# A change to a kernel

A Trainium2 kernel in Tile. Each change is traced through the code before it is run; then its result is given, and at the end why.

## The inputs

From the reference program:

~~~python
D_MODEL = 1024
BATCH = 1
SEQ = 512
DEPTH = 2
N_MIXERS = 2
N_META = 16
EXPAND = 2
E_POOL = EXPAND * D_MODEL
POOL_WINDOWS = (2, 4, 8, 16)
N_POOL_GROUPS = len(POOL_WINDOWS)
POOL_GROUP_DIM = E_POOL // N_POOL_GROUPS
E_HGRN = EXPAND * D_MODEL
HGRN_HEAD_DIM = 128
N_HGRN_HEADS = E_HGRN // HGRN_HEAD_DIM
CHUNK = 64
PAD_FRONT = (-N_META) % CHUNK
N_POOL_LAYERS = (DEPTH + 1) // 2
N_HGRN_LAYERS = DEPTH // 2
EPS = 1e-6
N_Q_HEADS = 8
N_KV_HEADS = 2
HEAD_DIM = 64
ATTN_WIDTH = N_Q_HEADS * HEAD_DIM
KV_WIDTH = N_KV_HEADS * HEAD_DIM
WINDOW = 128
ATTN_BLOCK = 128
GMLP_GROUPS = 4
GMLP_GROUP_DIM = 128
GMLP_WIDTH = GMLP_GROUPS * GMLP_GROUP_DIM
CHUNK_2 = 128
SPLITS = (ATTN_WIDTH, KV_WIDTH, KV_WIDTH, ATTN_WIDTH,
          GMLP_WIDTH, GMLP_WIDTH, GMLP_WIDTH, D_MODEL, D_MODEL)
IN_WIDTH = sum(SPLITS)
ALPHA = (2 * DEPTH) ** 0.25
BETA = (8 * DEPTH) ** -0.25
LN_EPS = 1e-5
_drawn_inputs = setup_inputs
def setup_inputs(seed=0):
    out = dict(first_inputs(seed))
    for name, value in second_inputs(seed + 1).items():
        if name != "x":
            out[name + "_2"] = value
    return out
def setup_inputs(seed=0):
    import zlib
    import numpy as np
    out = dict(_drawn_inputs(seed))
    spreads = {}
    factors = {'b_in_2': 8.0,
     'attn_sinks_2': 200.0,
     'gmlp_ln_g_2': 53.878,
     'gmlp_ln_b_2': 50.789,
     'w_spatial_2': 3.029,
     'b_spatial_2': 53.983,
     'b_out_2': 2.807,
     'w_branch_attn_2': 4.01}
    for name, (base, spread) in spreads.items():
        noise = np.random.default_rng([zlib.crc32(name.encode()), seed]).standard_normal(out[name].shape)
        drawn = base * np.exp(spread * noise) if base else spread * noise
        out[name] = __import__('jax').numpy.asarray(drawn.astype(out[name].dtype))
    for name, factor in factors.items():
        out[name] = (out[name] * factor).astype(out[name].dtype)
    return out
~~~

## The kernel

This version passes the check below. Parts that the changes do not touch are left out, as marked.

~~~python
from contextlib import ExitStack
import concourse.bass as bass
import concourse.tile as tile
from concourse import mybir
from concourse._compat import with_exitstack
F32 = mybir.dt.float32
F32R = mybir.dt.float32r
AF = mybir.ActivationFunctionType
ALU = mybir.AluOpType
AX = mybir.AxisListType
P = 128
D = 1024
SEQ = 512
NM = 16
L = SEQ + NM
HL = L // 2
KD = D // P
SLOT = 544
ALPHA = 2.0 ** 0.5
WINDOWS = (2, 4, 8, 16)
GROUP = 3600
RAW = 4
P1_SLOTS = 32
P2_SLOTS = 18
QCH = 388
QBUFS = 4
P3_SLOTS = 9
ATT = 9
ATT_P = 12
ATT_O = 5
ATT_AT = "vg0"
WAITS = {"za": (1, 0), "u": (1, 0), "zg": (1, 1)}
COLS = 3
CONSTS = 8
FIN = (8, 8, 8, 10)
POOL_LOW = ()
POOL_SQ = 0
NORM = (1, 1)
TAIL = "p6 i6 g6 p7 i7 o4 g7 o5"
LEVELS = (1, 2, 4, 8, 16, 32, 64)
ORDER = [s for pr in range(6) for s in (f"p{pr}", f"i{pr}", f"g{pr}", f"o{pr - 2}")]
ORDER = [s for s in ORDER if "-" not in s]
ORDER += TAIL.split()
class Job:
    def __init__(self, gen, wait, rank):
        self.gen, self.wait, self.rank = gen, wait, rank
        self.until = 0
        self.done, self.val = False, None
class Unit:
    def __init__(self, key, kt, nf, dmas, perm=False):
        self.key, self.kt, self.nf, self.dmas, self.perm = key, kt, nf, dmas, perm
class Net:
    def __init__(self, ctx, tc, t):
        self.ctx, self.tc, self.nc, self.t = ctx, tc, tc.nc, t
        self.n = 0
        self.const = ctx.enter_context(tc.tile_pool(name="const", bufs=1))
        self.wp = ctx.enter_context(tc.tile_pool(name="wp", bufs=3))
        self.big = ctx.enter_context(tc.tile_pool(name="big", bufs=1))
        self.small = ctx.enter_context(tc.tile_pool(name="small", bufs=4))
        self.ps = ctx.enter_context(
            tc.tile_pool(name="ps", bufs=2, space=bass.MemoryType.PSUM)
# ... lines 62 to 66 left out
    def name(self, s):
        self.n += 1
        return f"{s}_{self.n}"
    def pj(self):
        return self.ps.tile([P, 2, 512], F32, tag="pj", name=self.name("pj"), bufs=2)
    def pi(self):
        return self.ps.tile([P, 512], F32, tag="pi", name=self.name("pi"), bufs=4)
    def slot(self, dt=F32):
        return self.sp.tile([P, self.slotn], dt, tag="s", name=self.name("s"))
    def col(self, n, dt=F32, tag="c"):
        return self.small.tile([P, 8], dt, tag=tag, name=self.name(tag))[:, :n]
    def cst(self, shape, dt=F32):
        n = self.name("cst")
        return self.const.tile(shape, dt, tag=n, name=n)
    def plan_units(self):
        t = self.t
        self.plan = []
        std = lambda key, src, kt, nf: self.plan.append(Unit(key, kt, nf, lambda h: [
            (lambda r: r, src[h * kt * 64:(h + 1) * kt * 64, :].rearrange("(k p) f -> p k f", p=P))
        ]))
        for g in range(4):
            win = t["pool_w_in"][0]
            for u in range(2):
                c = g * 512 + u * 256
                std(f"v{g}{u}", win[:, c:c + 256], KD, 256)
            if g:
                self.plan_out("pool", g - 1, std)
            for u in range(2):
                c = 2048 + g * 512 + u * 256
                std(f"g{g}{u}", win[:, c:c + 256], KD, 256)
            std(f"grp{g}", t["pool_w_grp"][0, g], 4, 512)
        self.plan_out("pool", 3, std)
        for what, pr in ORDER:
            for part in {"p": (1, 0), "i": (2,), "g": (3,), "o": ()}[what]:
                c = part * 2048 + int(pr) * 256
                std(f"h{pr}{part}", t["hgrn_w_in"][0][:, c:c + 256], KD, 256)
            if what == "o":
                self.plan_hout(int(pr), std)
        self.plan_hout(6, std)
        self.plan_hout(7, std)
        for l in range(2):
            W = t["w_in_2"][l]
            std(f"kv{l}", W[:, 512:768], KD, 256)
            def perm(key, src):
                for u in range(2):
                    def dmas(h, u=u):
                        r0 = slice(h * 512, (h + 1) * 512)
                        return [(
                            lambda r, g=g: r.rearrange("p k (g c) -> p k g c", g=2)[:, :, g, :],
                            src[r0, g * 256 + u * 128:g * 256 + (u + 1) * 128].rearrange(
                                "(k p) c -> p k c", p=P),
                        ) for g in range(2)]
                    self.plan.append(Unit(f"{key}{l}{u}", KD, 256, dmas, perm=True))
            perm("q", W[:, 0:512])
            for key, c0 in (("u", 1280), ("vg", 1792), ("za", 768), ("zg", 2304)):
# ... lines 122 to 124 left out
                for u in range(2):
                    std(f"{key}{l}{u}", W[:, c0 + u * 256:c0 + (u + 1) * 256], KD, 256)
            Wa, Wg = t["w_branch_attn_2"][l], t["w_branch_gmlp_2"][l]
            def gates(m):
                for key, c0 in (("ga", 2816), ("gg", 3840)):
                    std(f"{key}{l}{m}", W[:, c0 + m * 256:c0 + (m + 1) * 256], KD, 256)
            def branch(m):
                sl = slice(m * 256, (m + 1) * 256)
                def dmas(h, Wa=Wa, Wg=Wg):
                    if h == 1:
                        return [(lambda r: r, Wg[:, sl].rearrange("(k p) f -> p k f", p=P))]
                    return [
                        (lambda r, g=g: r[64 * g:64 * g + 64],
                         Wa[256 * g:256 * g + 256, sl].rearrange("(k p) f -> p k f", p=64))
                        for g in range(2)
                    ]
                self.plan.append(Unit(f"br{l}{m}", KD, 256, dmas))
            def out(half):
                for u in range(2):
                    std(f"o{l}{half}{u}",
                        t["w_out_2"][l, half * 512:(half + 1) * 512, u * 512:(u + 1) * 512], 4, 512)
# ... lines 146 to 158 left out
        self.loaded = 0
        self.raws, self.ready, self.lows = {}, {}, []
    def plan_out(self, key, g, std):
        src = self.t["pool_w_out"][0, g * 512:(g + 1) * 512]
        for u in range(2):
            std(f"po{g}{u}", src[:, u * 512:(u + 1) * 512], 4, 512)
    def plan_hout(self, pr, std):
        std(f"ho{pr}", self.t["hgrn_w_out"][0, pr * 256:(pr + 1) * 256, :], 2, 1024)
    def load_next(self):
        m, h = divmod(self.loaded, 2)
        if m >= len(self.plan):
            return
        self.loaded += 1
        d = self.plan[m]
        raw = self.wp.tile([P, 1024], F32, tag="raw", name=self.name("raw"), bufs=RAW)
        self.raws[m, h] = raw
        r3 = raw.rearrange("p (k f) -> p k f", f=d.nf)
        for sel, s in d.dmas(h):
            self.nc.sync.dma_start(sel(r3), s)
    def split_next(self):
        nc = self.nc
        m, h = divmod(self.halves, 2)
        if m >= len(self.plan):
            return
        self.halves += 1
        d = self.plan[m]
        if h == 0:
            self.ready[m] = (
                self.wp.tile([P, 2048], F32R, tag="hi", name=self.name("hi")),
                self.wp.tile([P, 2048], F32R, tag="lo", name=self.name("lo")),
            )
        raw = self.raws.pop((m, h))
        hi, lo = (a[:, h * 1024:(h + 1) * 1024] for a in self.ready[m])
        if d.perm:
            pieces = []
            for j in range(2):
                r = raw.rearrange("p (k g c) -> p k g c", k=4, g=2)[:, :, :, 64 * j:64 * j + 64]
                o = [a.rearrange("p (k j g c) -> p k j g c", k=4, j=2, g=2)[:, :, j] for a in (hi, lo)]
                pieces.append((r, *o))
        else:
            pieces = [(raw, hi, lo)]
        for r, a, b in pieces:
            nc.scalar.copy(a, r)
        eng = nc.gpsimd if d.key[:2] in POOL_LOW else nc.vector
        def lows():
            for r, a, b in pieces:
                eng.tensor_tensor(b, r, a.bitcast(F32), op=ALU.subtract)
            self.load_next()
            return
            yield
        self.lows.append(self.spawn(lows(), 0, 2))
    def unit(self, key, keep=0):
        m = self.cur
        self.ahead = 2 - keep
        d = self.plan[m]
        assert d.key == key, (d.key, key)
        self.cur += 1
        while self.halves < 2 * (m + 1):
            self.split_next()
        while self.lows and len(self.lows) > self.halves - 2 * (m + 1):
            self.get(self.lows.pop(0))
        hi, lo = self.ready.pop(m)
        return tuple(a.rearrange("p (k f) -> p k f", k=d.kt) for a in (hi, lo))
    def spawn(self, gen, wait=0, rank=1):
        job = Job(gen, wait, rank)
        i = len(self.sides)
        while i > 0 and self.sides[i - 1].rank > rank:
            i -= 1
        self.sides.insert(i, job)
        return job
    def evac(self, gen, wait=0):
        return self.spawn(gen, wait, 0)
    def step(self, job):
        if job.wait > 0:
            job.wait -= 1
            return
        if job.until > self.clock:
            return
        try:
            us = next(job.gen)
            job.until = self.clock + 1000 * us if us else 0
        except StopIteration as e:
            job.done, job.val = True, e.value
            self.sides.remove(job)
    def after(self, t0, us):
        return max(0.001, us - (self.clock - t0) / 1000)
    def get(self, job):
        job.wait = 0
        while not job.done:
            job.until = 0
            self.step(job)
        return job.val
    def tick(self):
        for job in list(self.sides):
            if not job.done:
                self.step(job)
        if self.halves < 2 * (self.cur + self.ahead):
            self.split_next()
    def mm(self, out, w, x, start, stop):
        n = 1
        for d in x.shape[1:]:
            n *= d
        m = 1
        for d in w.shape[1:]:
            m *= d
        self.clock += max(0.42 * n, 0.82 * m) if x.dtype == F32R else 2 * max(0.84 * n, 0.82 * m)
        self.nc.tensor.matmul(out, w, x, start=start, stop=stop)
    def tr(self, out, x, ident):
        self.clock += 107
        self.nc.tensor.transpose(out, x, ident)
    def mm3(self, outs, w, x, kt, f0, ks=None):
        cost = 3 * sum(max(128, c1 - c0) for _, c0, c1 in outs)
        step = max(1, round(GROUP / cost))
        if kt == 4:
            step = max(2, min(step, 4))
        for k in ks or range(kt):
            xh, xl = x(k)
            for n, (wt, xt) in enumerate(((w[0], xh), (w[0], xl), (w[1], xh))):
                for o, c0, c1 in outs:
                    self.mm(
                        o,
                        wt[:, k, f0:f0 + P],
                        xt[:, c0:c1],
                        start=(k == 0 and n == 0),
                        stop=(k == kt - 1 and n == 2),
# ... lines 284 to 286 left out
    def proj_full(self, w, x, kt, f0):
        p = self.pj()
        self.mm3([(p[:, 0, :HL], 0, HL), (p[:, 1, :HL], HL, L)], w, x, kt, f0)
        return p[:, :, :HL]
    def hl(self, hi, lo, src):
        self.nc.scalar.copy(hi, src)
        yield
        self.nc.vector.tensor_tensor(lo, src, hi.bitcast(F32), op=ALU.subtract)
        return hi, lo
    def rsqrt(self, y, x):
        n, m = x.shape[1], x.shape[0]
        self.nc.gpsimd.tensor_tensor(y, x, self.mhalf[:m, :n], op=ALU.pow)
    def columns(self, cols, rows):
        nc = self.nc
        total = sum(r.shape[0] if not isinstance(r, list) else r[0].shape[0] for r in rows)
        rt = self.slot()
        o = 0
        for r in rows:
            if isinstance(r, list):
                n = r[0].shape[0]
                c = 0
                for piece in r:
                    m = piece.shape[1]
                    nc.gpsimd.dma_start(rt[o:o + n, c:c + m], piece)
                    c += m
            else:
                n = r.shape[0]
                nc.gpsimd.dma_start(rt[o:o + n, :P], r)
            o += n
        for _ in range(COLS):
            yield
        p = self.pi()
        self.tr(p[:, :total], rt[:total, :P], self.ident[:total, :total])
        yield
        nc.vector.tensor_copy(cols, p[:, :total])
    def start(self):
        nc, t, sp = self.nc, self.t, self.sp
        xt = self.big.tile([P, 4, D], F32, tag="resB", name="xtok")
        x = t["x"][0].rearrange("(j p) d -> p j d", p=P)
        mt = sp.tile([P, D], F32, tag="mt", name="mt", bufs=1)
        self.ident = self.cst([P, P])
        self.rc = self.cst([P, 16])
        wb = sp.tile([P, D], F32, tag="wb", name="wb", bufs=1)
        wrow = sp.tile([1, D], F32, tag="wrow", name="wrow", bufs=1)
        nc.sync.dma_start(wrow, t["norm_w"][0:1, :])
        nc.sync.dma_start(xt[:, 0, :], x[:, 0, :])
        nc.sync.dma_start(mt[:NM], t["meta_tokens"])
        nc.sync.dma_start(xt[:, 1, :], x[:, 1, :])
        nc.gpsimd.dma_start(self.ident, t["ident"])
        nc.gpsimd.dma_start(self.rc, t["rc"])
        self.load_next()
        self.load_next()
        for j in range(2, 4):
            nc.sync.dma_start(xt[:, j, :], x[:, j, :])
        while self.loaded < RAW:
            self.load_next()
        self.ones = self.cst([P, P])
        nc.vector.memset(self.ones, 1.0)
        self.mhalf = self.cst([P, 8])
        nc.vector.memset(self.mhalf, -0.5)
        wps = []
        for h in range(2):
            p = self.pi()
            self.mm(
                p, self.ones[:1, :], wrow[:, h * 512:(h + 1) * 512], start=True, stop=True
            )
            wps.append(p)
        xhi, xlo = self.new_x(L)
        self.x = lambda k: (xhi[:, k, :], xlo[:, k, :])
        hT = self.hT = self.big.tile([P, KD, L], F32, tag="resA", name="hT")
        tiles = [(mt[:NM], NM, 0)] + [(xt[:, j, :], P, NM + j * P) for j in range(4)]
        cols = sp.tile([P, 16], F32, tag="st", name="st", bufs=1)
        rs = [cols[:, i:i + 1] for i in range(5)]
        def stats(i):
            src, m, _ = tiles[i]
            junk = self.pj().rearrange("p a b -> p (a b)")[:m]
            ss = cols[:, 8 + i:9 + i]
            nc.scalar.activation(junk, src, AF.Square, accum_out=ss[:m])
            nc.vector.tensor_scalar(
                ss[:m], ss[:m], 1.0 / D, 1e-6, op0=ALU.mult, op1=ALU.add
            )
            self.rsqrt(rs[i][:m], ss[:m])
        def turn(src, m):
            ps = []
            for h in range(2):
                p = self.pi()
                for k in range(4):
                    c = (h * 4 + k) * P
                    self.tr(p[:, k * m:(k + 1) * m], src[:, c:c + P], self.ident[:m, :m])
                ps.append(p[:, :4 * m].rearrange("p (k t) -> p k t", k=4))
            return ps
        def norm(i):
            src, m, c0 = tiles[i]
            xn = sp.tile([P, D], F32, tag="xn", name=self.name("xn"), bufs=3)[:m]
            if i:
                nc.vector.scalar_tensor_tensor(
                    xn, src, rs[i][:m], wb[:m], op0=ALU.mult, op1=ALU.mult
                )
            else:
                nc.scalar.activation(xn, src, AF.Copy, scale=rs[i][:m])
                nc.gpsimd.tensor_tensor(xn, xn, wb[:m], op=ALU.mult)
            return xn
        def put(xn, i):
            src, m, c0 = tiles[i]
            sl = lambda h: (slice(None), slice(h * 4, h * 4 + 4), slice(c0, c0 + m))
            ps = turn(xn, m)
            for h in range(2):
                nc.scalar.copy(xhi[sl(h)], ps[h])
            for h in range(2):
                nc.vector.tensor_tensor(
                    xlo[sl(h)], ps[h], xhi[sl(h)].bitcast(F32), op=ALU.subtract
                )
        def raws(tiles):
            for src, m, c0 in tiles:
                for h, p in enumerate(turn(src, m)):
                    nc.scalar.copy(hT[:, h * 4:h * 4 + 4, c0:c0 + m], p)
                yield
        nc.vector.tensor_copy(wb[:, :512], wps[0])
        stats(1)
        nc.vector.tensor_copy(wb[:, 512:], wps[1])
        stats(0)
        stats(2)
        xns = [norm(i) for i in range(3)]
        for i in (1, 2, 0):
            if i:
                self.split_next()
                self.get(self.lows[-1])
            put(xns[i], i)
        def second():
            stats(3)
            stats(4)
            xs = [norm(i) for i in (3, 4)]
            yield
            for i in (3, 4):
                put(xs[i - 3], i)
                yield
            yield from raws(tiles[:1])
        self.raw_x = lambda: raws(tiles[1:])
        return self.spawn(second())
    def new_x(self, n):
        xhi = self.big.tile([P, KD, n], F32R, tag="xhi", name=self.name("xhi"))
        xlo = self.big.tile([P, KD, n], F32R, tag="xlo", name=self.name("xlo"))
        return xhi, xlo
    def silu2(self, z):
        nc = self.nc
        n = 1
        for s in z.shape[1:]:
            n *= s
        th = self.slot()[:, :n]
        tv = th
        if len(z.shape) == 3:
            tv = th.rearrange("p (a b) -> p a b", a=z.shape[1])
        nc.scalar.activation(tv, z, AF.Tanh, scale=0.5)
        yield
        nc.vector.scalar_tensor_tensor(tv, tv, 1.0, z, op0=ALU.add, op1=ALU.mult)
        return th
    def hgrn_q(self, z):
        nc = self.nc
        th = self.slot()[:, :512]
        nc.scalar.activation(th, z, AF.Tanh, scale=0.5)
        yield
        qq = self.sp.tile([P, 4, QCH], F32, tag="qq", name=self.name("qq"), bufs=QBUFS)
        ch = lambda a: a.rearrange("p (c t) -> p c t", c=4)
        nc.vector.scalar_tensor_tensor(
            qq[:, :, :P], ch(th), 1.0, ch(z), op0=ALU.add, op1=ALU.mult
        )
        yield
        odd = qq[:, :, 259:387].rearrange("p c (b four) -> p c b four", four=4)[:, :, :, 0:2]
        nc.scalar.copy(
            odd, qq[:, :, :P].rearrange("p c (b i two) -> p c b i two", i=2, two=2)[:, :, :, :, 1]
        )
        return qq
    def pool_u(self, zs, g, wait=0):
        return self.spawn(self.pool_mean(self.evac(self.pool_copy(zs), wait), g))
    def pool_copy(self, zs):
        nc = self.nc
        vp = self.slot()
        nc.gpsimd.memset(vp[:, :16], 0.0)
        for z, c0, c1 in zs:
            o = vp[:, 16 + c0:16 + c1]
            if len(z.shape) == 3:
                o = o.rearrange("p (a b) -> p a b", a=z.shape[1])
            nc.scalar.copy(o, z)
        return vp
        yield
    def pool_mean(self, copied, g):
# ... lines 473 to 487 left out
        nc.vector.scalar_tensor_tensor(
            u, s[:, 16:], 1.0 / w, vp[:, 16:], op0=ALU.mult, op1=ALU.subtract
        )
        nc.vector.tensor_tensor(u[:, :w], s[:, 16:16 + w], self.rc[:, :w], op=ALU.mult)
        nc.vector.tensor_tensor(u[:, :w], u[:, :w], vp[:, 16:16 + w], op=ALU.subtract)
        yield
        return (yield from self.hl(self.slot(F32R)[:, :L], self.slot(F32R)[:, :L], u))
    def pool_v(self, g):
        us = []
        for un in range(2):
            wt = self.unit(f"v{g}{un}")
            for f in range(2):
                z = self.proj_full(wt, self.x, KD, f * P)
                us.append(self.pool_u([(z, 0, L)], g, 1))
                self.tick()
        return us
    def pool_v_first(self):
        p0 = ExitStack()
        self.sp = p0.enter_context(self.tc.tile_pool(name="p0", bufs=1))
        second = self.start()
        tiles, us = [], []
        for un in range(2):
            wt = self.unit(f"v0{un}", un)
            for f in range(2):
                if un == 0:
                    p = self.pj()
                    halves = [p[:, 0, :HL], p[:, 1, :HL]]
                else:
                    halves = [self.pi()[:, :HL], None]
                self.mm3([(halves[0], 0, HL)], wt, self.x, KD, f * P)
                self.tick()
                tiles.append((wt, f, halves))
        self.get(second)
        p0.close()
        self.sp = self.enter_pool("p1", P1_SLOTS)
        for wt, f, halves in tiles:
            if halves[1] is None:
                halves[1] = self.pi()[:, :HL]
            self.mm3([(halves[1], HL, L)], wt, self.x, KD, f * P)
            us.append(self.pool_u([(halves[0], 0, HL), (halves[1], HL, L)], 0))
            self.tick()
        self.spawn(self.raw_x(), 2)
        return us
    def pool_gate(self, g):
        gs = []
        for un in range(2):
            wt = self.unit(f"g{g}{un}")
            for f in range(2):
                z = self.proj_full(wt, self.x, KD, f * P)
                gs.append(self.evac(self.silu2(z), 1))
                self.tick()
        return gs
    def pool_y(self, z, gate, col):
        y = self.slot()[:, :L]
        self.nc.vector.scalar_tensor_tensor(
            y.rearrange("p (a b) -> p a b", a=2), z, col,
            self.get(gate).rearrange("p (a b) -> p a b", a=2), op0=ALU.mult, op1=ALU.mult,
        )
        yield
        return (yield from self.hl(self.slot(F32R)[:, :L], self.slot(F32R)[:, :L], y))
    def pool_grp(self, us, gs, g):
        wt = self.unit(f"grp{g}")
        us = [self.get(u) for u in us]
        ys = []
        for d in range(4):
            z = self.proj_full(wt, lambda k: us[k], 4, d * P)
            i = 4 * g + d
            ys.append(self.evac(self.pool_y(z, gs[d], self.schalf[:, i:i + 1]), 1 if g < 3 else 0))
            self.tick()
        return ys
    def pool_out(self, ys, g):
        nc = self.nc
        def add(z, m):
            hv = self.hT[:, m, :].rearrange("p (a b) -> p a b", a=2)
            nc.vector.tensor_tensor(hv, hv, z, op=ALU.add)
            return
            yield
        ys = [self.get(y) for y in ys]
        for un in range(2):
            wt = self.unit(f"po{g}{un}")
            for f in range(4):
                z = self.proj_full(wt, lambda k: ys[k], 4, f * P)
                self.evac(add(z, un * 4 + f), 0)
                self.tick()
    def pool_out_last(self, ys):
# ... lines 573 to 576 left out
        def add(h, m, p, acc):
            hv = self.hT[:, m, h * HL:(h + 1) * HL]
            nc.vector.tensor_tensor(hv, hv, p, op=ALU.add)
            yield
            sq = acc if m == 0 else self.slot()[:, :HL]
            nc.scalar.activation(sq, hv, AF.Square)
            yield
            if m:
                (nc.gpsimd if m < POOL_SQ else nc.vector).tensor_tensor(acc, acc, sq, op=ALU.add)
        y = lambda k: self.get(ys[k])
        for h in range(2):
            c0, c1 = h * HL, (h + 1) * HL
            acc = self.sp.tile([P, HL], F32, tag=f"ss{h}", name=f"ss{h}", bufs=1)
            jobs = []
            ps = [self.pi()[:, :HL] for _ in range(2)]
            for m in range(2):
                self.mm3([(ps[m], c0, c1)], wts[0], y, 4, m * P, range(3))
            for m in range(8):
                p = ps[m] if m < 2 else self.pi()[:, :HL]
                self.mm3([(p, c0, c1)], wts[m // 4], y, 4, (m % 4) * P, (3,) if m < 2 else None)
                jobs.append(self.evac(add(h, m, p, acc)))
                self.tick()
            gens.append(self.spawn(self.norm_half(acc, c0, c1, jobs)))
        return gens
    def norm_half(self, acc, c0, c1, jobs):
# ... lines 602 to 608 left out
        yield NORM[0]
        n = c1 - c0
        blocks = [(b, min(P, n - b)) for b in range(0, n, P)]
        nb = len(blocks)
        ms = self.col(nb, tag="ms")
        nc.vector.memset(ms, 1.0)
        p = self.pi()
        for j, (b, m) in enumerate(blocks):
            self.mm(
                p[:m, 2 * j:2 * j + 2], acc[:, b:b + m], self.ones[:, :2], start=True, stop=True
            )
        for j, (b, m) in enumerate(blocks):
            nc.vector.tensor_scalar(
                ms[:m, j:j + 1], p[:m, 2 * j:2 * j + 1], 1.0 / D, 1e-6, op0=ALU.mult, op1=ALU.add
            )
        rs = self.col(nb, tag="rs")
        self.rsqrt(rs, ms)
        yield
        dg = self.slot()
        for j, (b, m) in enumerate(blocks):
            nc.vector.tensor_scalar(
                dg[:m, b:b + m], self.ident[:m, :m], rs[:m, j:j + 1], None, op0=ALU.mult
            )
        yield NORM[1]
        pb = self.pi()
        for b, m in blocks:
            self.mm(
                pb[:, b:b + m], self.ones[:m, :], dg[:m, b:b + m], start=True, stop=True
            )
        rb = self.sp.tile([P, HL], F32, tag="rbn", name=self.name("rbn"), bufs=2)
        nc.scalar.copy(rb, pb[:, :n])
        xhi, xlo = self.nx
        fs = []
        for k in range(KD):
            fs.append(self.slot()[:, :n])
            nc.gpsimd.tensor_tensor(fs[k], self.hT[:, k, c0:c1], rb, op=ALU.mult)
            if k % 4 == 3:
                yield
        for k, f in enumerate(fs):
            w = self.w1[:, k:k + 1]
            nc.scalar.activation(xhi[:, k, c0:c1], f, AF.Copy, scale=w)
            nc.vector.scalar_tensor_tensor(
                xlo[:, k, c0:c1], f, w, xhi[:, k, c0:c1].bitcast(F32),
                op0=ALU.mult, op1=ALU.subtract,
            )
            if k % 2 == 1:
                yield
    def block1_pool(self):
        us = self.pool_v_first()
        rows = lambda a: a.rearrange("l (r c) -> (l r) c", c=P)
        t = self.t
        cols = self.cst([P, 80])
        self.w1 = cols[:, 8:16]
        self.schalf = self.cst([P, 16])
        def consts():
            yield from self.columns(cols, [
                rows(t["norm_w"]), rows(t["pool_scale"]), rows(t["hgrn_lb_logits"]),
                rows(t["hgrn_o_norm"]),
            ])
            self.nc.vector.tensor_scalar(self.schalf, cols[:, 16:32], 0.5, None, op0=ALU.mult)
            yield
            yield from self.lb_columns(cols)
            yield from self.block2_consts()
        consts = self.spawn(consts(), 0, 2)
        ys = None
        for g in range(4):
            if g:
# ... lines 676 to 682 left out
    def block2_consts(self):
        nc, t = self.nc, self.t
        rows = lambda a: a.rearrange("l (r c) -> (l r) c", c=P)
        self.base = self.cst([P, 256])
        nc.gpsimd.dma_start(self.base, t["base"])
        self.tril = self.cst([P, P])
        nc.gpsimd.dma_start(self.tril, t["tril"])
        self.sinks = self.cst([P, 16])
        nc.gpsimd.dma_start(
            self.sinks, t["attn_sinks_2"].rearrange("l h -> (l h)").partition_broadcast(P)
        )
        cr = []
        for l in range(2):
            b = t["b_in_2"][l]
            r = lambda a: a.rearrange("(r c) -> r c", c=P)
            perm = lambda a: [
                a[0:256].rearrange("(j d) -> j d", d=64),
                a[256:512].rearrange("(j d) -> j d", d=64),
# ... lines 701 to 705 left out
    def lb_columns(self, colsA):
# ... lines 707 to 710 left out
        d0, d1 = self.cst([P, 16]), self.cst([P, 16])
        nc.vector.tensor_tensor(d0, l0, m, op=ALU.subtract)
        nc.vector.tensor_tensor(d1, l1, m, op=ALU.subtract)
        nc.vector.tensor_tensor(d1, d1, d0, op=ALU.subtract)
        th = self.cst([P, 16])
        yield
        nc.scalar.activation(th, d1, AF.Tanh, scale=0.5)
        yield
        self.c1 = self.cst([P, 16])
        self.c0 = self.cst([P, 16])
        self.c2 = self.cst([P, 16])
        nc.vector.tensor_scalar(self.c2, th, -0.5, 0.5, op0=ALU.mult, op1=ALU.add)
        nc.vector.tensor_scalar(self.c1, th, -0.25, 0.25, op0=ALU.mult, op1=ALU.add)
        nc.vector.tensor_scalar(self.c0, th, 0.25, 0.75, op0=ALU.mult, op1=ALU.add)
        self.onh = self.cst([P, 16])
        nc.vector.tensor_scalar(self.onh, colsA[:, 64:80], 0.5, None, op0=ALU.mult)
    def tok_major(self):
        nc = self.nc
        for j in range(4):
            for hf in range(2):
                p = self.pi()
                for k in range(4):
                    self.tr(
                        p[:, k * P:(k + 1) * P],
                        self.hT[:, hf * 4 + k, NM + j * P:NM + (j + 1) * P], self.ident,
                    )
                nc.scalar.copy(self.h1[:, j, hf * 512:(hf + 1) * 512], p)
                yield
    def hgrn_fp(self, z, h):
        nc = self.nc
        two = lambda a: a.rearrange("p (a b) -> p a b", a=2)
        sg = self.slot()[:, :L]
        nc.scalar.activation(two(sg), z, AF.Sigmoid, scale=-1.0)
        th = self.slot()[:, :L]
        nc.scalar.activation(two(th), z, AF.Tanh, scale=0.5)
        yield
        nc.vector.tensor_scalar(sg, sg, self.c2[:, h:h + 1], None, op0=ALU.mult)
        nc.vector.tensor_scalar(
            th, th, self.c1[:, h:h + 1], self.c0[:, h:h + 1], op0=ALU.mult, op1=ALU.add
        )
        return sg, th
    def hgrn_v(self, z):
        nc = self.nc
        iT = self.slot()[:, :L]
        nc.scalar.copy(iT.rearrange("p (a b) -> p a b", a=2), z)
        yield
        p = self.pi()
        for c in range(4):
            self.tr(
                p[:, c * P:(c + 1) * P], iT[:, NM + c * P:NM + (c + 1) * P], self.ident
            )
        p2 = self.pi()
        self.tr(p2[:, :P], iT[:, :P], self.ident)
        yield
        v = self.slot()[:, :512]
        nc.scalar.copy(v, p)
        m = self.sp.tile([P, P], F32, tag="vm", name=self.name("vm"), bufs=4)
        nc.gpsimd.memset(m, 0.0)
        nc.scalar.copy(m[:NM], p2[:NM, :P])
        return v, m
    def xr(self, k):
        return tuple(a[:, NM:] for a in self.x(k))
    def proj_real(self, key):
        wt = self.unit(key)
        for f in range(2):
            p = self.pj()[:, 0, :]
            self.mm3([(p, 0, 512)], wt, self.xr, KD, f * P)
            yield p
    def hgrn(self):
# ... lines 780 to 782 left out
        for what, pr in ORDER:
            pr = int(pr)
            if what == "p":
                kf, qs = self.hgrn_second() if pr == 0 else self.hgrn_fq(pr)
                st[pr] = {"kf": kf, "qs": qs, "v": [], "g": []}
                heads[pr] = [self.spawn(self.head(pr, f, st[pr]), 2 + f) for f in range(2)]
            elif what == "i":
                wt = self.unit(f"h{pr}2")
                for f in range(2):
                    z = self.proj_full(wt, self.x, KD, f * P)
                    st[pr]["v"].append(self.evac(self.hgrn_v(z), 1))
                    self.tick()
            elif what == "g":
                for z in self.proj_real(f"h{pr}3"):
                    st[pr]["g"].append(self.evac(self.silu2(z), 1))
                    self.tick()
            else:
                self.get(self.tokm)
                wt = self.unit(f"ho{pr}")
# ... lines 802 to 804 left out
                for j in range(4):
                    p = self.pj()
                    self.mm_out(p, [(yt, wt)], j, 2)
                    self.evac(self.add_h1(p, j), 1)
# ... lines 809 to 819 left out
        for j in range(4):
            p = self.pj()
            self.mm_out(p, pairs, j, 2)
            self.fin.append(self.evac(self.finish_rms(p, j)))
            self.tick()
    def hgrn_fq(self, pr):
        kf, qs = [], []
        wt = self.unit(f"h{pr}1")
        for f in range(2):
            z = self.proj_full(wt, self.x, KD, f * P)
            kf.append(self.evac(self.hgrn_fp(z, 2 * pr + f), 1))
            self.tick()
        for z in self.proj_real(f"h{pr}0"):
            qs.append(self.evac(self.hgrn_q(z), 1))
            self.tick()
        return kf, qs
    def hgrn_first(self, norms):
        wf, wq = self.unit("h01"), self.unit("h00", 1)
        xhi, xlo = self.nx
        self.x = lambda k: (xhi[:, k, :], xlo[:, k, :])
        self.get(norms[0])
        self.first = wf, wq, [self.pj() for _ in range(2)], [self.pi() for _ in range(2)]
        for _ in self.first_half(0):
            self.tick()
        self.get(norms[1])
    def first_half(self, h):
        wf, wq, pf, pq = self.first
        c0, c1 = h * HL, (h + 1) * HL
        a0 = max(c0, NM)
        for k in range(KD):
            for f in range(2):
                self.mm3([(pf[f][:, h, :HL], c0, c1)], wf, self.x, KD, f * P, (k,))
# ... lines 852 to 858 left out
    def hgrn_second(self):
        jobs = []
        for gen in self.first_half(1):
            jobs.append(self.evac(gen))
            self.tick()
        self.h1 = self.big.tile([P, 4, D], F32, tag="resB", name="h1tok")
        self.tokm = self.spawn(self.tok_major())
        return jobs[:2], jobs[2:]
    def add_h1(self, p, j):
        d = self.h1[:, j, :]
        self.nc.vector.tensor_tensor(d, d, p.rearrange("p a b -> p (a b)"), op=ALU.add)
        return
        yield
    def finish_rms(self, p, j):
# ... lines 873 to 876 left out
        ss, rs = self.col(1, tag="ss"), self.col(1, tag="rs")
        nc.scalar.activation(p, d, AF.Square, accum_out=ss)
# ... lines 879 to 882 left out
        nc.vector.scalar_tensor_tensor(d, d, rs, self.fw, op0=ALU.mult, op1=ALU.mult)
        yield self.after(t0, FIN[j])
        yield from self.transposed(d, j, *self.nx)
    def mm_out(self, p, parts, j, kt):
        nc = self.nc
        n = 0
# ... lines 889 to 900 left out
    def head(self, pr, fi, st):
        nc, sp = self.nc, self.sp
# ... lines 903 to 1020 left out
        rs = self.col(4, tag="rs")
        self.rsqrt(rs, ms)
        yield
        on = self.slot()[:, :512]
# ... lines 1025 to 1040 left out
        if pr not in self.ys:
            if pr == 0:
                self.yA = self.big.tile([P, 2, 2, 2, 512], F32R, tag="resA", name="yA")
# ... lines 1044 to 1050 left out
    def mean_sq(self, parts, ms, eps):
        nc = self.nc
        n = len(parts)
        st = self.small.tile([P, 4, 6], F32, tag="bst", name=self.name("bst"))
        ag = self.small.tile([P, 4, 2], F32, tag="bag", name=self.name("bag"))
# ... lines 1056 to 1063 left out
        )
    def transposed(self, src, j, xhi, xlo):
        nc = self.nc
        ps = []
        sl = lambda h: (slice(None), slice(h * 4, h * 4 + 4), slice(j * P, (j + 1) * P))
# ... lines 1069 to 1080 left out
    def htile(self, dt=F32):
        return self.sp.tile([P, 4, 512], dt, tag="H", name=self.name("H"), bufs=5)
    def rowpair(self, *srcs):
        r = self.htile().rearrange("p a b -> p (a b)")
        out = []
        for i, s in enumerate(srcs):
            o = r[:, i * D:i * D + s.shape[0]]
            self.nc.gpsimd.dma_start(o, s.partition_broadcast(P))
            out.append(o)
        return out
    def in_unit(self, key):
        wt = self.unit(key)
        for f in range(2):
            p = self.pi()
            self.mm3([(p, 0, 512)], wt, self.x, KD, f * P)
            yield p
    def silu2b(self, dst, p, cb, hb, b, mul=None):
        nc = self.nc
        th = self.slot()[:, :512]
        nc.scalar.activation(th, p, AF.Tanh, bias=hb[:, b:b + 1], scale=0.5)
        z = dst
        if mul is not None:
            z = self.slot()[:, :512]
        nc.scalar.activation(z, p, AF.Identity, bias=cb[:, b:b + 1])
        yield
        nc.vector.scalar_tensor_tensor(z, th, 1.0, z, op0=ALU.add, op1=ALU.mult)
        if mul is not None:
            nc.gpsimd.tensor_tensor(dst, mul, z, op=ALU.mult)
    def layer_consts(self, l, cols):
# ... lines 1110 to 1124 left out
        wT = self.sp.tile([P, 512], F32, tag="wT", name=self.name("wT"), bufs=1)
# ... lines 1126 to 1129 left out
        C = self.sp.tile([P, 512], F32, tag="C", name=self.name("C"), bufs=1)
# ... lines 1131 to 1138 left out
        xhi, xlo = self.nx
# ... lines 1140 to 1142 left out
        ps = [pkv[:, 0, :], pkv[:, 1, :], pq[:, 0, :], pq[:, 1, :], self.pi(), self.pi()]
# ... lines 1144 to 1153 left out
    def layer(self, l, xt, cols):
# ... lines 1155 to 1160 left out
        ks = [self.sp.tile([P, 512], F32R, tag=f"ks{i}", name=self.name("ks"), bufs=1) for i in range(3)]
        vtok = [self.sp.tile([P, 4, P], F32R, tag=f"vt{i}", name=self.name("vtok"), bufs=1) for i in range(2)]
        qs = [self.htile(F32R) for _ in range(2)]
        q8 = self.small.tile([P, 4], F32, tag="q8", name=self.name("q8"))
# ... lines 1165 to 1204 left out
        def resid():
            for j in range(4):
                nc.vector.scalar_tensor_tensor(
                    xt[:, j, :], xt[:, j, :], ALPHA, bout, op0=ALU.mult, op1=ALU.add
                )
                yield
        consts = self.spawn(self.layer_consts(l, cols))
        res = self.spawn(resid())
        def gelu(dst, p, b):
            nc.scalar.activation(dst, p, AF.Gelu, bias=cb[:, b:b + 1])
            return
            yield
        ya = self.big.tile([P, 2, 4, 512], F32R, tag="resA", name=self.name("ya"))
        z = {"zj": [], "ya": ya}
        def start(at):
            if at == ATT_AT:
                z["att"] = self.spawn(self.attention(l, qs, ks, vtok, z, need))
        def proj(key, job):
            jobs = []
            for un in range(2):
                start(key + str(un))
                for f, p in enumerate(self.in_unit(f"{key}{l}{un}")):
                    jobs.append(self.spawn(job(p, 2 * un + f), *WAITS[key]))
                    if key == "za":
                        z["zj"].append(jobs[-1])
                    self.tick()
            return jobs
# ... lines 1232 to 1260 left out
        def gate(s, p, b):
            nc.scalar.activation(s, p, AF.Tanh, bias=hb[:, b:b + 1], scale=0.5)
            return s
            yield
        def gates(m2):
            th = []
            for key, bo in (("ga", gab), ("gg", ggb)):
                for f, p in enumerate(self.in_unit(f"{key}{l}{m2}")):
                    th.append(self.evac(gate(self.slot()[:, :512], p, bo + 2 * m2 + f), 1))
                    self.tick()
            return th
        def merge(a, g, p, mt, m):
            nc.vector.scalar_tensor_tensor(a, a, 1.0, p[:, 0, :], op0=ALU.add, op1=ALU.mult)
            nc.vector.scalar_tensor_tensor(g, g, 1.0, p[:, 1, :], op0=ALU.add, op1=ALU.mult)
            nc.vector.tensor_tensor(a, a, g, op=ALU.add)
            yield
            yield from self.hl(mt[0][:, m, :], mt[1][:, m, :], a)
        def branch(m2, th, mt, wait=1):
            jobs = []
            wt = self.unit(f"br{l}{m2}")
            wa, wg = (tuple(w[:, i:i + 4] for w in wt) for i in (0, 4))
            for f in range(2):
# ... lines 1283 to 1286 left out
                a, g = self.get(th[f]), self.get(th[2 + f])
                jobs.append(self.evac(merge(a, g, p, mt, (2 * m2 + f) % 4), wait))
                self.tick()
            return jobs
# ... lines 1291 to 1294 left out
        mt = [self.htile(F32R), self.htile(F32R)]
# ... lines 1296 to 1302 left out
        def acc(p, j):
            d = xt[:, j, :]
            nc.vector.scalar_tensor_tensor(
                d, p.rearrange("p a b -> p (a b)"), 0.25, d, op0=ALU.mult, op1=ALU.add
            )
            return
            yield
# ... lines 1310 to 1314 left out
        mt = [self.htile(F32R), self.htile(F32R)]
# ... lines 1316 to 1332 left out
    def mm_out2(self, p, y, w, j):
        nc = self.nc
        for k in range(4):
            yh, yl = (a[:, k, j * P:(j + 1) * P] for a in y)
            for i, (a, b) in enumerate(((yh, 0), (yl, 0), (yh, 1))):
                for c in range(2):
                    self.mm(
                        p[:, c, :], a, w[c][b][:, k, :],
                        start=(k == 0 and i == 0), stop=(k == 3 and i == 2),
                    )
            if k < 3:
                self.tick()
# ... lines 1345 to 1353 left out
        ss, rs = self.col(1, tag="ss"), self.col(1, tag="rs")
        nc.scalar.activation(p, row, AF.Square, bias=nm, accum_out=ss)
# ... lines 1356 to 1370 left out
    def last_tile(self, xt, y, w, rows):
        nc, j = self.nc, 3
        st = self.small.tile([P, 4, 6], F32, tag="bst", name=self.name("bst"))
        ag = self.small.tile([P, 4, 2], F32, tag="bag", name=self.name("bag"))
        half = [slice(c * 512, (c + 1) * 512) for c in range(2)]
        row = xt[:, j, :]
        def acc(p, c):
            x = row[:, half[c]]
            nc.vector.scalar_tensor_tensor(x, p, 0.25, x, op0=ALU.mult, op1=ALU.add)
            nc.vector.bn_stats(st[:, c, :], x)
            return
            yield
# ... lines 1383 to 1398 left out
        ve, rs = self.col(1, tag="ms"), self.col(1, tag="rs")
# ... lines 1400 to 1410 left out
    def ln_v(self, p, vn, bias):
# ... lines 1412 to 1416 left out
        st = self.small.tile([P, 4, 6], F32, tag="bst", name=self.name("bst"))
        ag = self.small.tile([P, 4, 2], F32, tag="bag", name=self.name("bag"))
        nc.vector.bn_stats(st[:, 0, :], v)
        nc.vector.bn_aggr(ag[:, 0, :], st[:, :1, :])
        ve, rs = self.col(1, tag="ms"), self.col(1, tag="rs")
# ... lines 1422 to 1424 left out
        nc.vector.tensor_scalar(vn, v, ag[:, 0, 0:1], rs, op0=ALU.subtract, op1=ALU.mult)
    def mix(self, l, vn, u_, yg, cols, uz, att):
        nc = self.nc
        while not att.done:
# ... lines 1429 to 1466 left out
    def att_item(self, l, n, g, qs, ks, vtok, z, prev):
# ... lines 1468 to 1472 left out
        ps = [pq[:, jj, :].rearrange("p (a b) -> p a b", a=2)[:, :, :nk * P] for jj in range(2)]
# ... lines 1474 to 1555 left out
        sl = slice(n * P, (n + 1) * P)
        nc.vector.tensor_tensor(y, y, za[:, :, sl], op=ALU.mult)
        yield
        yield from self.hl(ya[:, 0, :, sl], ya[:, 1, :, sl], y)
    def run(self, stop=None):
        with self.tc.manual_schedule():
            return self.run_in_order(stop)
    def run_in_order(self, stop):
        nc, t, tc = self.nc, self.t, self.tc
        with ExitStack() as pools:
            self.enter_pool = lambda name, n: pools.enter_context(
                tc.tile_pool(name=name, bufs=n)
# ... lines 1568 to 1574 left out
        with tc.tile_pool(name="p2", bufs=P2_SLOTS) as sp:
            self.sp = sp
            self.masks = sp.tile([P, 5, 256], mybir.dt.uint8, tag="masks", name="masks", bufs=1)
            mf = sp.tile([P, 384], F32, tag="mf", name="mf", bufs=1)
# ... lines 1579 to 1584 left out
            self.fw = sp.tile([P, D], F32, tag="fw", name="fw", bufs=1)
# ... lines 1586 to 1592 left out
        with tc.tile_pool(name="p3", bufs=P3_SLOTS) as sp:
# ... lines 1594 to 1605 left out
@with_exitstack
def kernel_body(ctx, tc, t, stop=None):
    return Net(ctx, tc, t).run(stop)
def constants():
# ... lines 1610 to 1621 left out
    return {
        "ident": np.eye(P, dtype=np.float32),
        "rc": np.tile((1.0 / (np.arange(16) + 1.0)).astype(np.float32), (P, 1)),
# ... lines 1625 to 1628 left out
_INS = [
# ... lines 1630 to 1634 left out
def kernel(**inputs):
# ... lines 1636 to 1644 left out
    for name, a in given.items():
        arrays[f"in_{name}_dram"] = a
        t[name] = nc.dram_tensor(
            f"in_{name}_dram", a.shape, _mybir.dt.from_np(a.dtype), kind="ExternalInput"
        ).ap()
    t["out"] = nc.dram_tensor("out_0_dram", (1, SEQ, D), F32, kind="ExternalOutput").ap()
# ... lines 1651 to 1655 left out
~~~

## The check

Each version is built for the chip and then run in the instruction-level simulator with its race detector on. The run must end, and the outputs must be finite and agree with the reference within bounds. A version can fail by a data race, a semaphore race, a deadlock, NaN or inf, wrong values, a read of memory that it has not written, or a refusal by the build. The simulator fills memory that was never written with NaN and refuses most reads of bytes that still belong to an earlier tile. Tile gives a tile its slot at its first write; tiles of one tag take their slots in the order in which the code first writes them, while other ready work may be reordered; a deadlock over slots is found when the kernel is built.

## Change 1, to the kernel above

~~~diff
--- before.py
+++ after.py
@@ -330,7 +330,7 @@
         wrow = sp.tile([1, D], F32, tag="wrow", name="wrow", bufs=1)
         nc.sync.dma_start(wrow, t["norm_w"][0:1, :])
         nc.sync.dma_start(xt[:, 0, :], x[:, 0, :])
-        nc.sync.dma_start(mt[:NM], t["meta_tokens"])
+        nc.scalar.dma_start(mt[:NM], t["meta_tokens"])
         nc.sync.dma_start(xt[:, 1, :], x[:, 1, :])
         nc.gpsimd.dma_start(self.ident, t["ident"])
         nc.gpsimd.dma_start(self.rc, t["rc"])
@@ -357,68 +357,89 @@
         tiles = [(mt[:NM], NM, 0)] + [(xt[:, j, :], P, NM + j * P) for j in range(4)]
         cols = sp.tile([P, 16], F32, tag="st", name="st", bufs=1)
         rs = [cols[:, i:i + 1] for i in range(5)]
-        def stats(i):
+        xns = {}
+        def squares(i):
             src, m, _ = tiles[i]
-            junk = self.pj().rearrange("p a b -> p (a b)")[:m]
-            ss = cols[:, 8 + i:9 + i]
-            nc.scalar.activation(junk, src, AF.Square, accum_out=ss[:m])
-            nc.vector.tensor_scalar(
-                ss[:m], ss[:m], 1.0 / D, 1e-6, op0=ALU.mult, op1=ALU.add
-            )
-            self.rsqrt(rs[i][:m], ss[:m])
+            xns[i] = sp.tile([P, D], F32, tag="xn", name=self.name("xn"), bufs=3)[:m]
+            ss = cols[:m, 8 + i:9 + i]
+            if i:
+                nc.scalar.activation(xns[i], src, AF.Square, accum_out=ss)
+            else:
+                nc.vector.scalar_tensor_tensor(
+                    xns[i], src, 1.0, src, op0=ALU.mult, op1=ALU.mult, accum_out=ss
+                )
+        def scale(i):
+            m = tiles[i][1]
+            ss = cols[:m, 8 + i:9 + i]
+            nc.vector.tensor_scalar(ss, ss, 1.0 / D, 1e-6, op0=ALU.mult, op1=ALU.add)
+            self.rsqrt(rs[i][:m], ss)
+        def norm(i, c0=0, c1=D):
+            src, m, _ = tiles[i]
+            nc.vector.scalar_tensor_tensor(
+                xns[i][:, c0:c1], src[:, c0:c1], rs[i][:m], wb[:m, c0:c1],
+                op0=ALU.mult, op1=ALU.mult,
+            )
         def turn(src, m):
-            ps = []
-            for h in range(2):
+            if m == NM:
                 p = self.pi()
-                for k in range(4):
-                    c = (h * 4 + k) * P
-                    self.tr(p[:, k * m:(k + 1) * m], src[:, c:c + P], self.ident[:m, :m])
-                ps.append(p[:, :4 * m].rearrange("p (k t) -> p k t", k=4))
-            return ps
-        def norm(i):
-            src, m, c0 = tiles[i]
-            xn = sp.tile([P, D], F32, tag="xn", name=self.name("xn"), bufs=3)[:m]
-            if i:
-                nc.vector.scalar_tensor_tensor(
-                    xn, src, rs[i][:m], wb[:m], op0=ALU.mult, op1=ALU.mult
-                )
-            else:
-                nc.scalar.activation(xn, src, AF.Copy, scale=rs[i][:m])
-                nc.gpsimd.tensor_tensor(xn, xn, wb[:m], op=ALU.mult)
-            return xn
-        def put(xn, i):
-            src, m, c0 = tiles[i]
-            sl = lambda h: (slice(None), slice(h * 4, h * 4 + 4), slice(c0, c0 + m))
-            ps = turn(xn, m)
-            for h in range(2):
-                nc.scalar.copy(xhi[sl(h)], ps[h])
-            for h in range(2):
-                nc.vector.tensor_tensor(
-                    xlo[sl(h)], ps[h], xhi[sl(h)].bitcast(F32), op=ALU.subtract
-                )
+                for k in range(KD):
+                    self.tr(p[:, k * m:(k + 1) * m], src[:, k * P:(k + 1) * P], self.ident[:m, :m])
+                return [p[:, :KD * m].rearrange("p (k t) -> p k t", k=KD)]
+            p = self.pj()
+            for k in range(KD):
+                self.tr(p[:, k // 4, k % 4 * P:(k % 4 + 1) * P], src[:, k * P:(k + 1) * P], self.ident)
+            return [p[:, h, :].rearrange("p (k t) -> p k t", k=4) for h in range(2)]
+        def high(i):
+            _, m, c0 = tiles[i]
+            ps = turn(xns[i], m)
+            n = KD // len(ps)
+            parts = []
+            for h, p in enumerate(ps):
+                sl = (slice(None), slice(h * n, h * n + n), slice(c0, c0 + m))
+                nc.scalar.copy(xhi[sl], p)
+                parts.append((sl, p))
+            return parts
+        def low(parts):
+            for sl, p in parts:
+                nc.vector.tensor_tensor(xlo[sl], p, xhi[sl].bitcast(F32), op=ALU.subtract)
         def raws(tiles):
             for src, m, c0 in tiles:
-                for h, p in enumerate(turn(src, m)):
-                    nc.scalar.copy(hT[:, h * 4:h * 4 + 4, c0:c0 + m], p)
+                ps = turn(src, m)
+                n = KD // len(ps)
+                for h, p in enumerate(ps):
+                    nc.scalar.copy(hT[:, h * n:h * n + n, c0:c0 + m], p)
                 yield
+        squares(0)
+        scale(0)
         nc.vector.tensor_copy(wb[:, :512], wps[0])
-        stats(1)
+        norm(0, 0, 512)
+        squares(1)
+        scale(1)
+        squares(2)
         nc.vector.tensor_copy(wb[:, 512:], wps[1])
-        stats(0)
-        stats(2)
-        xns = [norm(i) for i in range(3)]
-        for i in (1, 2, 0):
-            if i:
-                self.split_next()
-                self.get(self.lows[-1])
-            put(xns[i], i)
+        norm(1)
+        scale(2)
+        norm(0, 512)
+        norm(2)
+        self.split_next()
+        first = high(1)
+        meta = high(0)
+        rest = high(2)
+        low(first)
+        self.get(self.lows[-1])
+        low(meta)
+        low(rest)
+        self.split_next()
+        self.get(self.lows[-1])
         def second():
-            stats(3)
-            stats(4)
-            xs = [norm(i) for i in (3, 4)]
-            yield
             for i in (3, 4):
-                put(xs[i - 3], i)
+                squares(i)
+                scale(i)
+            for i in (3, 4):
+                norm(i)
+            yield
+            for i in (3, 4):
+                low(high(i))
                 yield
             yield from raws(tiles[:1])
         self.raw_x = lambda: raws(tiles[1:])
~~~

### Trace

1. The diff, in order.
- `nc.scalar.dma_start(mt[:NM], ...)` moves one load from the SP queue to ACT.
- `stats` becomes `squares` and `scale`. The junk output moves from a `pj` PSUM tile to an `xn` tile (bufs=3), and item 0 sums its squares on VectorE.
- `norm` takes a column range and runs on VectorE only.
- `turn` uses one `pi` for the 16-row meta tile, and one `pj` (two banks) for a 128-row tile. It used two `pi` before.
- `put` becomes `high` and `low`; `raws` follows the new `turn`.
- The main sequence is reordered.
- `second()` now calls `squares`, `scale`, `norm`, then `low(high(i))` for i = 3, 4.

2. ACT load. The Trainium skill's DMA page names SP and ACT as the two HWDGE issuers, so this plain F32 copy is legal there. `squares(0)` reads `mt[:NM]`, which this DMA writes, and Tile derives that wait. This closes.

3. `xn` slots. `squares(0)`, `squares(1)`, `squares(2)` write three tiles first, filling three slots. In `second`, `squares(3)` and `squares(4)` need two of them back. The last readers are the transposes in `high(1)`, `high(0)`, `high(2)`, all issued before `second` is spawned. This closes.

4. Contents of `xn`. Squares fill all 1024 columns. `norm(0, 0, 512)` and `norm(0, 512)` then overwrite both halves, and `norm(1)`, `norm(2)` overwrite all. Both `wb` halves are copied before a norm reads them: `wb[:, :512]` precedes `norm(0, 0, 512)`, and `wb[:, 512:]` precedes the other norms. No squared value reaches a transpose.

5. Statistics operands. `ss` is `cols[:m, 8+i]`, F32, written whole by `accum_out` before `scale` reads it. In `squares(0)` both tensor inputs are the same `mt[:NM]`, so both start in partition 0's quadrant. GpSimd's pow reads only SBUF. The Trainium skill does not say in so many words that scalar_tensor_tensor carries an accumulator output; nothing printed forbids it.

6. Shapes in `turn`. For m = 16, eight transposes of 16 columns fill 128 columns of one bank, and the view is `(k t)` with k = 8, so `n = KD // 1 = 8`. For m = 128, `p[:, k // 4, k % 4 * P:...]` puts four transposes in each of two banks, and `n = 4`. Column bases are i=1: 16, i=2: 144, i=3: 272, i=4: 400. All match `xhi` slices.

7. PSUM in the main sequence. `wps` holds two `pi`, both evacuated into `wb`. `high(1)` takes a `pj`, `high(0)` a `pi`, and `high(2)` the other `pj`. `low(first)`, `low(meta)`, `low(rest)` are then issued with nothing else asking for `pj`. Both `pj` slots become free. No problem so far.

8. Split order. `self.split_next()` appends a job to `self.lows`, and `self.get(self.lows[-1])` finishes it. A later `unit` pops jobs already done, and `get` on such a job returns at once. This closes.

9. `second()` and the `pj` tag (bufs=2). Question: can `high(3)` and `high(4)` get a `pj` while `pool_v_first` runs? For un = 0, each f does `p = self.pj()` with `halves = [p[:, 0, :HL], p[:, 1, :HL]]`. Only `halves[0]` is multiplied in that loop, over columns 0 to 264. `halves[1]` is written in the second loop, after `self.get(second)`, and `pool_u` reads both only after that. So the f=0 tile and the f=1 tile each keep a `pj` slot until after all of `second` has been issued.

10. Tick count, by hand. `second` is spawned with wait 0 and its yields are bare, so it advances one step per tick. Step A does squares and norms of 3 and 4. Step B is `low(high(3))`, step C is `low(high(4))`. `unit` calls `split_next` and `get`, not `tick`. In `mm3`, cost = 3 * 264 = 792 and `step = round(3600 / 792) = 5`; kt is 8, so the clamp for 4 does not apply. The tick condition inside `mm3` is partly left out. A tick every fifth k gives one inside each call of eight, and `pool_v_first` adds one after each call.

11. Running it. The f=0 matmul writes first and takes slot 1. The inner tick runs step A. The tick after runs step B: `high(3)` takes slot 2, and its copies and subtractions free it. The f=1 matmul then takes slot 2. The inner tick of f=1 runs step C: `high(4)` writes a new `pj` while both slots are held. If `mm3` had no inner tick, step B itself would meet both slots held at the tick after f=1. In both counts a `pj` is asked for in vain.

12. Could a holder be freed anyway? The f=0 tile is released after its `pool_copy`, which needs the `halves[1]` matmul. That matmul is issued on TensorE after `self.get(second)`, behind the transposes of `high(4)`; the Trainium skill's TensorE page says matmuls start and complete in program order. It also reads `xhi` columns 264 to 528, which include 400 to 528, written by `high(4)` itself. The data dependence alone therefore closes the cycle, and reordering of other ready work cannot break it. The f=1 tile is held in the same way.

13. Why the old form escaped. The old `put` took two `pi` for each tile; un = 1 holds two of four, so two remain. Its `pj` use in `stats` was junk issued in step A, before f=1's tile, with one `pj` slot still free. The change moves the transposes onto the tag whose two slots are both held across `second`.

14. What could escape. Step C would have to be issued before f=1's first write, which needs three ticks by then. With step 5 over eight k, that requires two ticks inside one `mm3` call, for instance at k = 0 and k = 5. Those lines are not printed, so this stays possible, though it is the less natural count.

15. Later `raws(tiles[1:])`. Each trip takes a `pj` and issues its copies at once, while the projections' evacuations do not depend on `hT` from `raws`. No data cycle appears in the printed lines.

16. Weighing. Data flow, operands and `xn` slots hold. The fault met first is the slot wait of step 11: the `pj` for `high(4)` waits for a release that depends on `high(4)`. Tile would be expected to report it at the build as a deadlock. The remaining doubt is the hidden tick condition in `mm3`.

Verdict before the run: it deadlocks (chance of passing: 12 in 100).

### Result

The version deadlocked.

~~~text
DeadlockException: Deadlock detected!
Tile pj_31_245 (needed by I-246, InstMatmult from kernel.py::268) is waiting for a slot of tag 'pj' of pool 'ps' (bufs=2); all of that tag's slots are held by pj_23_174, pj_30_229.
Tile raw_32_259 (needed by I-260, InstDMACopy from kernel.py::177) is waiting for a slot of tag 'raw' of pool 'wp' (bufs=4); all of that tag's slots are held by raw_21_165, raw_22_172, raw_29_226, raw_6_95.
If the tiles on a line above must be live at the same time, raise bufs= for their tag or give some of them another tag.
  line 1672, in kernel: with _tile.TileContext(nc) as tc:
~~~

## Trying a fix

Step 11 found it: `pj_31_245`, the `high(4)` tile, meets `pj_23_174` and `pj_30_229`, the f=0 and f=1 projections. The blocked `raw_32_259` is likely a follower: the subtraction freeing `raw_6_95` follows `low(high(4))` on VectorE. `second` needs `pi`; only startup may use `pj`.

~~~diff
--- before.py
+++ after.py
@@ -380,5 +380,5 @@
                 op0=ALU.mult, op1=ALU.mult,
             )
-        def turn(src, m):
+        def turn(src, m, wide=False):
             if m == NM:
                 p = self.pi()
@@ -386,11 +386,15 @@
                     self.tr(p[:, k * m:(k + 1) * m], src[:, k * P:(k + 1) * P], self.ident[:m, :m])
                 return [p[:, :KD * m].rearrange("p (k t) -> p k t", k=KD)]
-            p = self.pj()
+            if wide:
+                p = self.pj()
+                ps = [p[:, h, :] for h in range(2)]
+            else:
+                ps = [self.pi() for _ in range(2)]
             for k in range(KD):
-                self.tr(p[:, k // 4, k % 4 * P:(k % 4 + 1) * P], src[:, k * P:(k + 1) * P], self.ident)
-            return [p[:, h, :].rearrange("p (k t) -> p k t", k=4) for h in range(2)]
+                self.tr(ps[k // 4][:, k % 4 * P:(k % 4 + 1) * P], src[:, k * P:(k + 1) * P], self.ident)
+            return [p.rearrange("p (k t) -> p k t", k=4) for p in ps]
         def high(i):
             _, m, c0 = tiles[i]
-            ps = turn(xns[i], m)
+            ps = turn(xns[i], m, i < 3)
             n = KD // len(ps)
             parts = []
~~~

`high(3)` and `high(4)` now take two `pi` each, as the old `put` did, so neither waits for a projection held across `second`. Even un=1 holds only two of four `pi`. Startup keeps its two `pj` tiles before any projection writes, and `raws` returns to its earlier tag. No pool grows. The remaining risk is a value or race fault in the reordered statistics, hidden until now; the data flow in the printed lines gives no sign of one. Chance of passing: 88 in 100.

The patched version passed the check.

The run confirms that the patched version passes, though it was not run on a chip. It cures the deadlock by taking `high(3)` and `high(4)` off the held tag. It gives up the two-bank `pj` form there and in `raws`; startup keeps it. "only startup may use `pj`" is too strong: `high(3)` fitted, and no run tested `raws` alone.

## Why change 1 failed

A tile that is asked for while all slots of its tag are held must not feed the work that releases them. Here the rule comes from `bufs=2` on `pj`, together with the late `halves[1]` matmuls in `pool_v_first`. Before the change, `put` made its transposes in `pi` (four bufs), of which un = 0 holds none.

On a chip. The build stops while the instructions are being ordered, so no program exists and nothing reaches a chip.

The trace in hindsight. Steps 9 to 12 decided it, and they hold. Step 10's count, one tick after five k, rested on the left-out tick lines of `mm3`; between `pj_30_229` and `pj_31_245` lie 15 ids, the matmuls of five k, which supports it. That settles step 14's doubt: `high(4)` did not get its slot before the f=1 tile. Step 7 holds for the main sequence, and the patched version keeps `pj` there. The last sentence of step 13 is too wide: both slots are held only from the first write of the f=1 tile on, so `high(3)` still found one, as step 11 says.

To carry over. When a change moves scratch tiles to another tag, count the tiles of that tag which are held while the moved code runs, and check whether their release depends on what that code writes.
